# Hybrid trunk layer: state-space scan and convolution branches with residual normalised output

A Trainium2 kernel in Tile, and a series of changes to it. Each change is traced through the code, then its result is given.

The kernel normalises the input rows, transposes them on TensorE and splits them into two fp16 halves, so that each product in a projection is three fp16 matmuls accumulated in PSUM. `plan` lists the projections as items, and `body` walks them as a software pipeline: weights are loaded three items ahead, squared and scaled one or two ahead, and each item's `take` evacuates PSUM one iteration later. Generators carry the longer work: `ssd` is the state-space scan of a group, `conv31` is a 31-tap chain that `fill` and `fill_to` feed into spare VectorE time, and `layernorm_stats` follows once all chains are summed. The last 32 items project both branches into fp32 rows held in `self.acc`, and `finish` applies the final norm and stores them. Tile derives the waits between engines from tile accesses, while `manual_schedule` names TensorE, VectorE and ScalarE as the engines whose order the code sets.

## The inputs

The reference program's inputs, by name, type and shape:

~~~text
x: float32 [1, 512, 2048]
norm_w: float32 [1, 2048]
w_in: float32 [1, 2048, 12320]
ssm_conv_w: float32 [1, 4, 4096]
ssm_conv_b: float32 [1, 4096]
dt_bias: float32 [1, 32]
a_log: float32 [1, 32]
d_skip: float32 [1, 32]
ssm_norm_w: float32 [1, 2048]
conf_conv_w: float32 [1, 31, 2048]
conf_conv_b: float32 [1, 2048]
ln_w: float32 [1, 2048]
ln_b: float32 [1, 2048]
w_out: float32 [1, 4096, 2048]
final_norm_w: float32 [2048]
~~~

## The kernel

This version passes the check below.

~~~python
from contextlib import ExitStack
import numpy as np
import concourse.bass as bass
import concourse.bass_isa as bass_isa
import concourse.tile as tile
from concourse import mybir
from concourse.masks import make_identity
from concourse._compat import with_exitstack
F32 = mybir.dt.float32
F16 = mybir.dt.float16
BF16 = mybir.dt.bfloat16
I32 = mybir.dt.int32
AF = mybir.ActivationFunctionType
ALU = mybir.AluOpType
PSUM = bass.MemoryType.PSUM
DRAM = bass.MemoryType.DRAM
P = 128
S = 512
D = 2048
KT = D // P
TT = S // P
NH = 32
NG = 8
HG = NH // NG
GC = D // NG
KC = 31
EPS = 1e-5
PAIRS = (4, 2, 2, 2, 2, 2, 2, 0)
ITEM_NS = 10400.0
class Split:
    def __init__(self, hi, lo, inv):
        self.hi, self.lo, self.inv = hi, lo, inv
    def cols(self, a, b):
        return self.hi[:, a:b], self.lo[:, a:b]
class Vector:
    def __init__(self, nc):
        self.nc, self.ns = nc, 0.0
    def __getattr__(self, name):
        op = getattr(self.nc.vector, name)
        def call(out, *a, **k):
            n = 1
            for x in out.shape[1:]:
                n *= x
            self.ns += 70.0 + n * 1.05
            return op(out, *a, **k)
        return call
class Kernel:
    def __init__(self, ctx, tc, t, out):
        self.ctx, self.tc, self.nc, self.t, self.out = ctx, tc, tc.nc, t, out
        self.v = Vector(tc.nc)
        pool = self.pool
        self.const = pool("const", 1)
        self.raw = pool("raw", 3)
        self.wsp = pool("wsp", 3)
        self.big = pool("big", 1)
        self.mix = pool("mix", 1)
        self.ccp = pool("ccp", 4)
        self.wk = pool("wk", 1)
        self.tiny = pool("tiny", 4)
        self.pp = pool("pp", 4, space=PSUM)
        self.ps = pool("ps", 3, space=PSUM)
        self.pst = pool("pst", 1, space=PSUM)
        self.dram = pool("dram", 1, space=DRAM)
        self.posts, self.taps, self.turn, self.pe_later = [], [], 0, []
    def pool(self, name, bufs, **kw):
        return self.ctx.enter_context(self.tc.tile_pool(name=name, bufs=bufs, **kw))
    def small(self, name, n=1, dtype=F32):
        return self.tiny.tile([P, n], dtype, name=name)
    def th(self):
        return self.wk.tile([P, S], F32, name="th", bufs=3)
    def rsqrt(self, a, x, b):
        v = self.v
        v.tensor_single_scalar(b.bitcast(I32), x.bitcast(I32), 1, op=ALU.logical_shift_right)
        v.tensor_scalar(a.bitcast(I32), b.bitcast(I32), -1.0, float(0x5F3759DF), op0=ALU.mult, op1=ALU.add)
        for _ in range(3):
            v.scalar_tensor_tensor(b, a, -0.5, x, op0=ALU.mult, op1=ALU.mult)
            v.tensor_tensor(b, b, a, op=ALU.mult)
            v.scalar_tensor_tensor(a, b, 1.5, a, op0=ALU.add, op1=ALU.mult)
        return a
    def peak(self, s):
        m = self.small("sc_m")
        self.nc.gpsimd.partition_all_reduce(m, s, P, bass_isa.ReduceOp.max)
        return m
    def scales(self, m, bound=0, keep=None):
        v = self.v
        v.tensor_scalar_max(m, m, 2.0 ** -100)
        e = self.small("sc_e", 1, I32)
        v.tensor_scalar(e, m.bitcast(I32), 1, 0x7F800000, op0=ALU.logical_shift_right, op1=ALU.bitwise_and)
        sc = self.small("sc_s", 1, I32)
        v.tensor_scalar(sc, e, -1.0, float((205 - bound) << 23), op0=ALU.mult, op1=ALU.add)
        inv = self.const.tile([P, 1], I32, name=keep) if keep else self.small("sc_i", 1, I32)
        v.tensor_scalar(inv, e, 1.0, float((49 + bound) << 23), op0=ALU.mult, op1=ALU.add)
        return sc.bitcast(F32), inv.bitcast(F32)
    def low(self, lo, x, sc, hi):
        self.v.scalar_tensor_tensor(lo, x, sc, hi, op0=ALU.mult, op1=ALU.subtract)
    def mm(self, out, pairs):
        n = len(pairs)
        for i, (l, r) in enumerate(pairs):
            for j, (a, b) in enumerate(((l[0], r[0]), (l[0], r[1]), (l[1], r[0]))):
                self.nc.tensor.matmul(out, a, b, start=(i == 0 and j == 0), stop=(i == n - 1 and j == 2))
    def ut(self, k, a=0, b=S):
        return self.u[0][:, k, a:b], self.u[1][:, k, a:b]
    def load(self, i):
        if i != self.n_loaded or i >= len(self.items):
            return
        self.n_loaded += 1
        it = self.items[i]
        it["raw"] = []
        for ap in it["w"]:
            w = self.raw.tile([P, 2048], F32, name="raw")[:, :ap.shape[1]]
            self.nc.sync.dma_start(w, ap)
            it["raw"].append(w)
    def squares(self, i):
        if i >= len(self.items):
            return
        it = self.items[i]
        it["hi"], total = [], None
        for k, w in enumerate(it["raw"]):
            hi = self.wsp.tile([P, 2048], F16, name="w_h", bufs=4)[:, :w.shape[1]]
            s = self.small(f"sq{k}")
            self.nc.scalar.activation(hi.bitcast(BF16), w, AF.Square, accum_out=s)
            if total is not None:
                self.v.tensor_tensor(s, s, total, op=ALU.add)
            total = s
            it["hi"].append(hi)
        it["peak"] = self.peak(total)
    def scale(self, i):
        if i < len(self.items):
            self.items[i]["sc"], self.items[i]["inv"] = self.scales(self.items[i]["peak"])
    def high(self, i):
        if i < len(self.items):
            it = self.items[i]
            for w, hi in zip(it["raw"], it["hi"]):
                self.nc.scalar.activation(hi, w, AF.Copy, scale=it["sc"])
    def lows(self, i):
        if i >= len(self.items):
            return
        it = self.items[i]
        it["parts"] = []
        for w, hi in zip(it["raw"], it["hi"]):
            lo = self.wsp.tile([P, 2048], F16, name="w_l", bufs=3)[:, :w.shape[1]]
            self.low(lo, w, it["sc"], hi)
            it["parts"].append(Split(hi, lo, it["inv"]))
    def inv_of(self, it, factor=None):
        x = self.small("inv" if factor is None else f"inv{factor}")
        if factor is None:
            self.v.tensor_tensor(x, it["inv"], self.u_inv, op=ALU.mult)
        else:
            self.v.scalar_tensor_tensor(x, it["inv"], factor, self.u_inv, op0=ALU.mult, op1=ALU.mult)
        return x
    def fill(self, n=1):
        for _ in range(n):
            if not self.taps:
                return
            chain = self.taps[self.turn % min(2, len(self.taps))]
            self.turn += 1
            try:
                next(chain)
            except StopIteration:
                self.taps.remove(chain)
    def fill_to(self, ns):
        while self.taps and self.v.ns < ns:
            self.fill()
    def conv31(self, ct, gl, taps):
        v = self.v
        c = self.cc_tile(ct)
        v.tensor_scalar(c, gl, taps[:, KC - 1:KC], self.conf_b[:, ct:ct + 1], op0=ALU.mult, op1=ALU.add)
        yield
        for d in range(1, KC):
            v.scalar_tensor_tensor(c[:, d:], gl[:, :S - d], taps[:, KC - 1 - d:KC - d], c[:, d:],
                                   op0=ALU.mult, op1=ALU.add)
            if d < KC - 1:
                yield
        self.n_conv += 1
        first, last = self.n_conv == 1, self.n_conv == KT
        self.pe_later.append(lambda: self.nc.tensor.matmul(self.lnps, self.ones, c, start=first, stop=last))
    def cc_tile(self, ct):
        return self.cc[ct // 4][:, (ct % 4) * S:(ct % 4 + 1) * S]
    def constants(self):
        nc, t, c = self.nc, self.t, self.const
        self.ident = c.tile([P, P], F32, name="ident")
        make_identity(nc, self.ident)
        def load(name, shape):
            x = c.tile(shape, F32, name="c_" + name)
            nc.gpsimd.dma_start(x, t[name])
            return x
        self.norm_w = load("norm_w", [P, KT])
        self.snw = load("ssm_norm_w", [P, KT])
        rows = c.tile([P, 3, NH], F32, name="rows")
        nc.gpsimd.dma_start(rows, t["head_rows"].partition_broadcast(P))
        self.dt_bias, self.a_log, self.d_skip = (rows[:, i, :] for i in range(3))
        self.conf_w = load("conf_w", [P, KT, KC])
        self.conf_b = load("conf_b", [P, KT])
        self.conv4_w = load("conv4_w", [P, 32, 4])
        self.conv4_b = load("conv4_b", [P, 32])
        self.ln_w = load("ln_w", [P, KT])
        self.ln_b = load("ln_b", [P, KT])
        self.ones = c.tile([P, P], F32, name="ones")
        nc.gpsimd.memset(self.ones, 1.0)
        self.tri = self.wk.tile([P, GC], F32, name="xdt", bufs=2)[:, :P]
        nc.gpsimd.memset(self.tri, 1.0)
        nc.gpsimd.affine_select(out=self.tri, in_=self.tri, compare_op=ALU.is_ge, fill=0.0, base=0,
                                pattern=[[1, P]], channel_multiplier=-1)
        self.mask = c.tile([P, P], F32, name="mask")
        nc.gpsimd.memset(self.mask, 0.0)
        nc.gpsimd.affine_select(out=self.mask, in_=self.mask, compare_op=ALU.is_ge, fill=-30000.0, base=0,
                                pattern=[[1, P]], channel_multiplier=-1)
    def norm_scales(self):
        c = self.const
        j = c.tile([P, 2, KT], F32, name="sqj")
        s = c.tile([P, 2], F32, name="sqs")
        got = []
        for i, (w, bound) in enumerate(((self.norm_w, 6), (self.snw, 4))):
            self.nc.scalar.activation(j[:, i], w, AF.Square, accum_out=s[:, i:i + 1])
            sc, inv = self.scales(self.peak(s[:, i:i + 1]), bound, f"inv_n{i}")
            ws = c.tile([P, KT], F32, name=f"ws{i}")
            self.v.tensor_scalar_mul(ws, w, sc)
            got.append((ws, inv))
        (self.norm_ws, self.u_inv), (self.snws, self.y_inv) = got
    def input_norm(self):
        nc, v = self.nc, self.v
        self.u = [self.big.tile([P, KT, S], F16, name=f"big{i}") for i in range(2)]
        xs, rows, ss = [], [], self.const.tile([P, TT], F32, name="ss")
        self.load(0)
        for i in range(TT):
            x = self.ccp.tile([P, D], F32, name="cc")
            for q, eng in enumerate((nc.sync, nc.scalar)):
                eng.dma_start(x[:, q * 1024:(q + 1) * 1024], self.t["x"][i * P:(i + 1) * P, q * 1024:(q + 1) * 1024])
            xs.append(x)
        self.load(1)
        self.load(2)
        diag = self.wk.tile([P, TT, P], F32, name="m", bufs=2)
        self.norm_scales()
        self.squares(0)
        for i, x in enumerate(xs):
            junk = self.mix.tile([P, D], F16, name="mixh0")
            nc.scalar.activation(junk.bitcast(BF16), x, AF.Square, accum_out=ss[:, i:i + 1])
            if i == 0:
                self.scale(0)
                self.high(0)
                self.lows(0)
            ms = self.small("msq")
            v.tensor_scalar(ms, ss[:, i:i + 1], 1.0 / D, EPS, op0=ALU.mult, op1=ALU.add)
            r = self.rsqrt(self.small("rs1a"), ms, self.small("rs1b"))
            dg = diag[:, i, :]
            v.tensor_scalar_mul(dg, self.ident, r)
            rows.append((x, dg))
        early = 7
        banks = [(self.pp if k % 2 == 0 else self.ps).tile([P, S], F32, name="pp" if k % 2 == 0 else "ps")
                 for k in range(early)]
        def turn(ps, k, i):
            x, dg = rows[i]
            nc.tensor.matmul(ps[:, i * P:(i + 1) * P], x[:, k * P:(k + 1) * P], dg, start=True, stop=True)
        for i in range(TT - 1):
            for k in range(early):
                turn(banks[k], k, i)
        for k in range(KT):
            if k < early:
                ps = banks[k]
                turn(ps, k, TT - 1)
            else:
                ps = (self.pp if k % 2 == 0 else self.ps).tile([P, S], F32, name="pp" if k % 2 == 0 else "ps")
                for i in range(TT):
                    turn(ps, k, i)
            hi, lo = self.ut(k)
            nc.scalar.activation(hi, ps, AF.Copy, scale=self.norm_ws[:, k:k + 1])
            self.low(lo, ps, self.norm_ws[:, k:k + 1], hi)
            if k == KT // 2:
                self.squares(1)
    def project(self, it):
        it["ps"] = self.pp.tile([P, S], F32, name="pp")
        w = it["parts"][0]
        self.mm(it["ps"], [(w.cols(k * P, (k + 1) * P), self.ut(k)) for k in range(KT)])
    def project_dt(self, it):
        it["ps"] = self.pp.tile([P, S], F32, name="pp")
        w = it["parts"][0]
        for i in range(TT):
            self.mm(it["ps"][:, i * NH:(i + 1) * NH],
                    [(self.ut(k, i * P, (i + 1) * P), w.cols(k * NH, (k + 1) * NH)) for k in range(KT)])
    def project_z(self, it):
        it["ps"] = [self.pp.tile([P, S], F32, name="pp") for _ in range(2)]
        for i in range(TT):
            self.mm(it["ps"][i // 2][:, (i % 2) * GC:(i % 2 + 1) * GC],
                    [(self.ut(k, i * P, (i + 1) * P), it["parts"][k // 8].cols((k % 8) * GC, (k % 8 + 1) * GC))
                     for k in range(KT)])
    def take_dt(self, it):
        self.posts.append(self.head_tables(it))
        return
        yield
    def head_tables(self, it):
        nc, c, v = self.nc, self.const, self.v
        sh = [P, TT, NH]
        bc = lambda row: row.unsqueeze(1).broadcast_to(sh)
        flat = lambda x: x.rearrange("p t h -> p (t h)")
        room = self.wk.tile([P, 8, TT, NH], F32, name="z")
        raw, ex, q, w2, acc, dt, adt = (room[:, i] for i in range(7))
        psv = it["ps"][:, :TT * NH].rearrange("p (t h) -> p t h", t=TT)
        v.scalar_tensor_tensor(raw, psv, self.inv_of(it), bc(self.dt_bias), op0=ALU.mult, op1=ALU.add)
        nc.scalar.activation(ex, raw, AF.Abs)
        nc.scalar.activation(ex, ex, AF.Exp, scale=-1.0)
        ea = self.wk.tile([P, NH], F32, name="ea")
        nc.scalar.activation(ea, self.a_log, AF.Exp)
        v.tensor_scalar_add(q, ex, 2.0)
        v.reciprocal(q, q)
        v.tensor_tensor(q, q, ex, op=ALU.mult)
        v.tensor_tensor(w2, q, q, op=ALU.mult)
        v.tensor_scalar(acc, w2, 2.0 / 19, 2.0 / 17, op0=ALU.mult, op1=ALU.add)
        for k in (15, 13, 11, 9, 7, 5, 3, 1):
            v.tensor_tensor(acc, acc, w2, op=ALU.mult)
            v.tensor_scalar_add(acc, acc, 2.0 / k)
        v.tensor_tensor(acc, acc, q, op=ALU.mult)
        v.scalar_tensor_tensor(dt, raw, 0.0, acc, op0=ALU.max, op1=ALU.add)
        v.scalar_tensor_tensor(adt, dt, -1.0, bc(ea), op0=ALU.mult, op1=ALU.mult)
        got = []
        def sums():
            pc = self.ps.tile([P, S], F32, name="ps")
            nc.tensor.matmul(pc[:, 0:P], self.tri, flat(adt), start=True, stop=True)
            nc.tensor.matmul(pc[:, P:2 * P], self.ones, flat(adt), start=True, stop=True)
            got.append(pc)
        yield sums
        T = lambda name: c.tile(sh, F32, name=name)
        self.cum, tot = T("cum"), room[:, 7]
        v.tensor_copy(flat(self.cum), got[0][:, 0:P])
        v.tensor_copy(flat(tot), got[0][:, P:2 * P])
        self.dth, self.dcd, self.expa, self.dtot = T("dth"), T("dcd"), T("expa"), T("dtot")
        v.tensor_tensor(raw, tot, self.cum, op=ALU.subtract)
        nc.scalar.activation(raw, raw, AF.Exp)
        nc.scalar.activation(ex, self.cum, AF.Exp)
        nc.scalar.activation(self.dtot, tot, AF.Exp)
        v.tensor_scalar_mul(self.dth, dt, 0.5)
        self.dh = c.tile([P, NH], F32, name="dh")
        v.tensor_scalar_mul(self.dh, self.d_skip, 0.5)
        v.scalar_tensor_tensor(self.dcd, dt, 0.25, raw, op0=ALU.mult, op1=ALU.mult)
        v.tensor_scalar_mul(self.expa, ex, 0.5)
        self.half_ln = []
        for w in (self.ln_w, self.ln_b):
            h = c.tile([P, KT], F32, name=f"half_ln{len(self.half_ln)}")
            v.tensor_scalar_mul(h, w, 0.5)
            self.half_ln.append(h)
        def turn():
            pt = self.ps.tile([P, S], F32, name="ps")
            for i in range(TT):
                nc.tensor.transpose(pt[:NH, i * P:(i + 1) * P], self.cum[:, i, :], self.ident)
            got.append(pt)
        yield turn
        ct = self.th()[:NH]
        v.tensor_copy(ct, got[1][:NH])
        self.cum_rows = self.dram.tile([NH, S], F32, name="cum_rows")
        nc.sync.dma_start(self.cum_rows, ct)
    def conv4(self, name, ct):
        def take(it):
            nc, v, ps = self.nc, self.v, it["ps"]
            taps = self.small("taps4", 4)
            v.tensor_scalar_mul(taps, self.conv4_w[:, ct, :], self.inv_of(it))
            acc = self.wk.tile([P, S], F32, name=name, bufs=2 if name[0] == "x" else 1)
            nc.scalar.activation(acc, ps, AF.Identity, scale=taps[:, 3:4], bias=self.conv4_b[:, ct:ct + 1])
            self.fill(1)
            for d in (1, 2, 3):
                v.scalar_tensor_tensor(acc[:, d:], ps[:, :S - d], taps[:, 3 - d:4 - d], acc[:, d:],
                                       op0=ALU.mult, op1=ALU.add)
                if d < 3:
                    self.fill(1)
            yield
            th = self.th()
            nc.scalar.activation(th, acc, AF.Tanh, scale=0.5)
            yield
            v.scalar_tensor_tensor(acc, th, 1.0, acc, op0=ALU.add, op1=ALU.mult)
            self.group[name] = acc
        return take
    def take_z(self, it):
        z = self.wk.tile([P, TT, GC], F32, name="z")
        hz = self.inv_of(it, 0.5)
        ths = []
        for j in range(2):
            ths.append(self.th())
            self.nc.scalar.activation(ths[j], it["ps"][j], AF.Tanh, scale=hz)
        yield
        yield
        for j in range(2):
            self.v.scalar_tensor_tensor(z[:, 2 * j:2 * j + 2, :].rearrange("p t c -> p (t c)"), ths[j], 1.0,
                                        it["ps"][j], op0=ALU.add, op1=ALU.mult)
        self.group["z"] = (z, hz)
    def take_ca(self, it):
        self.gate = self.th()
        self.nc.scalar.activation(self.gate, it["ps"], AF.Tanh, scale=self.inv_of(it, 0.5))
        return
        yield
    def take_cv(self, ct):
        def take(it):
            if ct % 4 == 0:
                self.cc.append(self.ccp.tile([P, 4 * S], F32, name="cc"))
            taps = self.wk.tile([P, KC], F32, name="taps31", bufs=4)
            self.v.tensor_scalar_mul(taps, self.conf_w[:, ct, :], self.inv_of(it, 0.5))
            gl = self.wk.tile([P, S], F32, name="glu", bufs=4)
            self.v.scalar_tensor_tensor(gl, self.gate, 1.0, it["ps"], op0=ALU.add, op1=ALU.mult)
            self.taps.append(self.conv31(ct, gl, taps))
            return
            yield
        return take
    def ssd(self, g):
        nc, wk, v, gr = self.nc, self.wk, self.v, self.group
        x0, x1, bT, cT = gr["x0"], gr["x1"], gr["bT"], gr["cT"]
        hs = slice(g * HG, (g + 1) * HG)
        y = wk.tile([P, TT, GC], F32, name="y")
        ss = self.small("yss", TT)
        v4 = lambda ap: ap.rearrange("p (h c) -> p h c", h=HG)
        hb = lambda tab: tab.unsqueeze(2).broadcast_to([P, HG, GC // HG])
        cs = lambda c: slice(c * P, (c + 1) * P)
        st = {}
        def rows(c):
            r = wk.tile([P, HG, P], F32, name="cumb", bufs=1)
            nc.sync.dma_start(r, self.cum_rows[hs, cs(c)].partition_broadcast(P))
            st["rows"] = r
        def first(c):
            pt = self.ps.tile([P, S], F32, name="ps")
            nc.tensor.transpose(pt[:, 0:P], x0[:, cs(c)], self.ident)
            nc.tensor.transpose(pt[:, P:2 * P], x1[:, cs(c)], self.ident)
            if c < TT - 1:
                nc.tensor.transpose(pt[:, 2 * P:3 * P], bT[:, cs(c)], self.ident)
            nc.tensor.matmul(pt[:, 3 * P:], bT[:, cs(c)], cT[:, cs(c)], start=True, stop=True)
            st["pt"] = pt
        def after_first(c):
            pt, m = st["pt"], wk.tile([P, HG, P], F32, name="m", bufs=2)
            for h in range(HG):
                hh = g * HG + h
                v.scalar_tensor_tensor(m[:, h, :], st["rows"][:, h, :], self.cum[:, c, hh:hh + 1], self.mask,
                                       op0=ALU.subtract, op1=ALU.min)
            nc.scalar.activation(m, m, AF.Exp)
            if c < TT - 1:
                rows(c + 1)
            st["xdt"] = xdt = wk.tile([P, GC], F32, name="xdt", bufs=2)
            v.tensor_tensor(v4(xdt), v4(pt[:, :GC]), hb(self.dth[:, c, hs]), op=ALU.mult)
            v.tensor_tensor(v4(y[:, c, :]), v4(pt[:, :GC]), hb(self.dh[:, hs]), op=ALU.mult)
            if c < TT - 1:
                st["xdd"] = xdd = wk.tile([P, GC], F32, name="xdd")
                v.tensor_tensor(v4(xdd), v4(pt[:, :GC]), hb(self.dcd[:, c, hs]), op=ALU.mult)
                st["bt"] = bt = wk.tile([P, P], F32, name="btok")
                nc.scalar.copy(bt, pt[:, 2 * P:3 * P])
            v.scalar_tensor_tensor(m, m, 0.25, pt[:, 3 * P:].unsqueeze(1).broadcast_to([P, HG, P]),
                                   op0=ALU.mult, op1=ALU.mult)
            st["m"] = m
        def second(c):
            st["py"] = py = self.ps.tile([P, S], F32, name="ps")
            if c < TT - 1:
                st["pn"] = pn = self.ps.tile([P, S], F32, name="ps")
                nc.tensor.matmul(pn[:, :GC], st["bt"], st["xdd"], start=True, stop=True)
            if c > 0:
                nc.tensor.matmul(py[:, GC:], cT[:, cs(c)], st["prev"], start=True, stop=True)
            for h in range(HG):
                hc = slice(h * 64, (h + 1) * 64)
                nc.tensor.matmul(py[:, hc], st["m"][:, h, :], st["xdt"][:, hc], start=True, stop=True)
        def after_second(c):
            py = st["py"]
            if c < TT - 1:
                nxt = wk.tile([P, GC], F32, name="prev", bufs=2)
                if c == 0:
                    nc.scalar.copy(nxt, st["pn"][:, :GC])
                else:
                    v.tensor_tensor(v4(nxt), v4(st["prev"]), hb(self.dtot[:, c, hs]), op=ALU.mult)
                    v.tensor_tensor(nxt, nxt, st["pn"][:, :GC], op=ALU.add)
                st["prev"] = nxt
            yc = y[:, c, :]
            if c > 0:
                yo = wk.tile([P, GC], F32, name="yo")
                v.tensor_tensor(v4(yo), v4(py[:, GC:]), hb(self.expa[:, c, hs]), op=ALU.mult)
                v.tensor_tensor(yc, yc, py[:, :GC], op=ALU.add)
                v.tensor_tensor(yc, yc, yo, op=ALU.add)
            else:
                v.tensor_tensor(yc, yc, py[:, :GC], op=ALU.add)
            z, hz = gr["z"]
            v.scalar_tensor_tensor(yc, yc, hz, z[:, c, :], op0=ALU.mult, op1=ALU.mult)
            junk = wk.tile([P, GC], F32, name="yo").bitcast(BF16)
            nc.scalar.activation(junk[:, :GC], yc, AF.Square, accum_out=ss[:, c:c + 1])
        rows(0)
        yield lambda: first(0)
        for c in range(TT):
            if c > 0:
                after_second(c - 1)
            after_first(c)
            def both(c=c):
                second(c)
                if c < TT - 1:
                    first(c + 1)
            yield both
        after_second(TT - 1)
        ms = self.small("yms", TT)
        v.tensor_scalar(ms, ss, 1.0 / GC, EPS, op0=ALU.mult, op1=ALU.add)
        r = self.rsqrt(self.small("rs4a", TT), ms, self.small("rs4b", TT))
        for c in range(TT):
            v.tensor_scalar_mul(y[:, c, :], y[:, c, :], r[:, c:c + 1])
        st["out"] = []
        def turn():
            for j in range(2):
                ps = self.ps.tile([P, S], F32, name="ps")
                for c in range(TT):
                    nc.tensor.transpose(ps[:, cs(c)], y[:, c, j * P:(j + 1) * P], self.ident)
                st["out"].append(ps)
        yield turn
        for j, ps in enumerate(st["out"]):
            kt = g * 2 + j
            m = self.mixed[kt // 4]
            sl = slice((kt % 4) * S, (kt % 4 + 1) * S)
            nc.scalar.activation(m.hi[:, sl], ps, AF.Copy, scale=self.snws[:, kt:kt + 1])
            self.low(m.lo[:, sl], ps, self.snws[:, kt:kt + 1], m.hi[:, sl])
    def layernorm_stats(self):
        nc, v = self.nc, self.v
        mu = self.wk.tile([P, S], F32, name="mu")
        nc.scalar.activation(mu, self.lnps, AF.Copy, scale=1.0 / D)
        vps = self.pst.tile([P, S], F32, name="pst")
        for q in range(4):
            sqs = []
            for ct in range(4 * q, 4 * q + 4):
                c = self.cc_tile(ct)
                v.tensor_tensor(c, c, mu, op=ALU.subtract)
                sq = self.wk.tile([P, S], F32, name="glu", bufs=4)
                nc.scalar.activation(sq, c, AF.Square)
                sqs.append(sq)
            def sums(q=q, sqs=sqs):
                for j, sq in enumerate(sqs):
                    nc.tensor.matmul(vps, self.ones, sq, start=(q == 0 and j == 0), stop=(q == 3 and j == 3))
            yield sums
        ms = self.th()
        v.tensor_scalar(ms, vps, 1.0 / D, EPS, op0=ALU.mult, op1=ALU.add)
        self.rstd = self.rsqrt(self.wk.tile([P, S], F32, name="mu"), ms, self.th())
    def take_cg(self, ct):
        def take(it):
            nc, v, wk = self.nc, self.v, self.wk
            c = self.cc_tile(ct)
            hg, qg = self.inv_of(it, 0.5), self.inv_of(it, 0.25)
            v.tensor_tensor(c, c, self.rstd, op=ALU.mult)
            tg, tv = self.th(), self.th()
            nc.scalar.activation(tg, it["ps"], AF.Tanh, scale=hg)
            lv = wk.tile([P, S], F32, name="glu", bufs=4)
            nc.scalar.activation(lv, c, AF.Identity, scale=self.ln_w[:, ct:ct + 1], bias=self.ln_b[:, ct:ct + 1])
            nc.scalar.activation(tv, c, AF.Tanh, scale=self.half_ln[0][:, ct:ct + 1],
                                 bias=self.half_ln[1][:, ct:ct + 1])
            v.scalar_tensor_tensor(tg, tg, 1.0, it["ps"], op0=ALU.add, op1=ALU.mult)
            yield
            yield
            v.scalar_tensor_tensor(lv, tv, 1.0, lv, op0=ALU.add, op1=ALU.mult)
            v.scalar_tensor_tensor(c, lv, qg, tg, op0=ALU.mult, op1=ALU.mult)
            if ct % 4 == 3:
                self.done.append(ct // 4)
        return take
    def split_conv(self):
        p = self.done.pop(0)
        nc, wk = self.nc, self.wk
        if p == 0:
            hi = wk.tile([P, 4 * S], F16, name="z")
            lo = wk.tile([P, 4 * S], F16, name="y")
        else:
            both = self.ccp.tile([P, 4 * S], F32, name="cc").bitcast(F16)
            hi, lo = both[:, :4 * S], both[:, 4 * S:]
        s = self.small("sqc")
        nc.scalar.activation(hi.bitcast(BF16), self.cc[p], AF.Square, accum_out=s)
        sc, inv = self.scales(self.peak(s), 0, f"inv_c{p}")
        nc.scalar.activation(hi, self.cc[p], AF.Copy, scale=sc)
        self.low(lo, self.cc[p], sc, hi)
        self.mixed[4 + p] = Split(hi, lo, inv)
    def project_out(self, d, p):
        def go(it):
            if d == 0 and p == 0:
                self.start_output()
            m, w = self.mixed[p], it["parts"][0]
            it["ps"] = []
            for i in range(TT):
                if p % 2 == 0:
                    ps = self.pp.tile([P, S], F32, name="pp")
                elif i < 3:
                    ps = self.ps.tile([P, S], F32, name="ps")
                else:
                    ps = self.pst.tile([P, S], F32, name="pst")
                self.mm(ps, [(m.cols(k * S + i * P, k * S + (i + 1) * P), w.cols(k * S, (k + 1) * S))
                             for k in range(4)])
                it["ps"].append(ps)
        return go
    def start_output(self):
        nc = self.nc
        self.acc = [self.big.tile([P, 2, D], F32, name=f"big{i}") for i in range(2)]
        for i in range(TT):
            nc.sync.dma_start(self.row(i), self.t["x"][i * P:(i + 1) * P, :])
        self.oss = self.const.tile([P, TT, 4], F32, name="oss")
    def row(self, i):
        return self.acc[i // 2][:, i % 2, :]
    def take_out(self, d, p):
        def take(it):
            nc, v = self.nc, self.v
            ds = slice(d * S, (d + 1) * S)
            sc = self.small("osc")
            v.tensor_tensor(sc, it["inv"], self.mixed[p].inv, op=ALU.mult)
            if d == 0 and p == 7:
                self.fw = self.ccp.tile([P, D], F32, name="cc")
                nc.gpsimd.dma_start(self.fw, self.t["final_norm_w"].partition_broadcast(P))
            for i in range(TT):
                row = self.row(i)[:, ds]
                v.scalar_tensor_tensor(row, it["ps"][i], sc, row, op0=ALU.mult, op1=ALU.add)
                if p == 7:
                    junk = self.wk.tile([P, GC], F32, name="yo").bitcast(BF16)
                    nc.scalar.activation(junk, row, AF.Square, accum_out=self.oss[:, i, d:d + 1])
                if p == 7 and d == 3:
                    self.finish(i)
            return
            yield
        return take
    def finish(self, i):
        nc, v, row = self.nc, self.v, self.row(i)
        s2, ms = self.small("f_s", 2), self.small("f_v")
        v.tensor_tensor(s2, self.oss[:, i, 0:2], self.oss[:, i, 2:4], op=ALU.add)
        v.tensor_tensor(ms, s2[:, 0:1], s2[:, 1:2], op=ALU.add)
        v.tensor_scalar(ms, ms, 1.0 / D, EPS, op0=ALU.mult, op1=ALU.add)
        r = self.rsqrt(self.small("rs1a"), ms, self.small("rs1b"))
        for q, eng in enumerate((nc.sync, nc.scalar)):
            qs = slice(q * 1024, (q + 1) * 1024)
            v.scalar_tensor_tensor(row[:, qs], row[:, qs], r, self.fw[:, qs], op0=ALU.mult, op1=ALU.mult)
            eng.dma_start(self.out[i * P:(i + 1) * P, qs], row[:, qs])
    def plan(self):
        t = self.t
        items = []
        def add(w, pe, take, units=1, start=None):
            items.append({"w": w, "pe": pe, "take": take, "units": units, "start": start})
        blk = lambda i: [t["w_blk"][i]]
        ct0 = 0
        for g, pairs in enumerate(PAIRS):
            ct0 += pairs
            for ct in range(ct0 - pairs, ct0):
                add(blk(48 + ct), self.project, self.take_ca)
                if ct == 0:
                    add([t["w_dt"]], self.project_dt, self.take_dt, 0.5)
                add(blk(32 + ct), self.project, self.take_cv(ct))
            add(blk(2 * g), self.project, self.conv4("x0", 2 * g))
            add(blk(2 * g + 1), self.project, self.conv4("x1", 2 * g + 1))
            add(blk(16 + g), self.project, self.conv4("bT", 16 + g))
            add(blk(24 + g), self.project, self.conv4("cT", 24 + g))
            add([t["w_z"][g, 0], t["w_z"][g, 1]], self.project_z, self.take_z, 2, lambda g=g: self.ssd(g))
        for ct in range(KT):
            add(blk(64 + ct), self.project, self.take_cg(ct))
        for d in range(4):
            for p in range(8):
                add([t["w_o"][d, p]], self.project_out(d, p), self.take_out(d, p))
        self.items, self.n_loaded = items, 0
    def run(self):
        self.plan()
        self.group, self.cc, self.done, self.mixed = {}, [], [], [None] * 8
        self.constants()
        E = mybir.EngineType
        with self.tc.manual_schedule(engines={E.PE, E.DVE, E.Activation}):
            self.body()
    def body(self):
        self.input_norm()
        for i in range(4):
            self.mixed[i] = Split(self.mix.tile([P, 4 * S], F16, name=f"mixh{i}"),
                                  self.mix.tile([P, 4 * S], F16, name=f"mixl{i}"), self.y_inv)
        self.lnps = self.pst.tile([P, S], F32, name="pst")
        take, stats, self.n_conv = iter(()), False, 0
        for i, it in enumerate(self.items):
            self.v.ns = 0.0
            self.scale(i + 1)
            next(take, None)
            self.high(i + 1)
            next(take, None)
            self.lows(i + 1)
            next(take, None)
            for _ in take:
                pass
            self.load(i + 3)
            self.squares(i + 2)
            if it["start"]:
                self.posts.append(it["start"]())
            later, self.pe_later = self.pe_later, []
            for post in list(self.posts):
                self.fill(1)
                got = next(post, None)
                if got is None:
                    self.posts.remove(post)
                else:
                    later.append(got)
            if self.done and len(self.cc) == 4 and not self.posts:
                self.split_conv()
            self.fill_to(ITEM_NS * it["units"])
            if self.n_conv == KT and not self.pe_later and not stats:
                stats = True
                self.posts.append(self.layernorm_stats())
            it["pe"](it)
            for go in later:
                go()
            take = it["take"](it)
            it.pop("raw", None)
        for _ in take:
            pass
@with_exitstack
def hybrid_trunk_kernel(ctx, tc, tensors, out):
    Kernel(ctx, tc, tensors, out).run()
def _layout(inp):
    a = {k: np.asarray(v) for k, v in inp.items()}
    c = np.ascontiguousarray
    w = a["w_in"][0].reshape(KT, P, -1)
    cols = lambda lo, n: w[:, :, lo:lo + n]
    def blocks(lo, n):
        b = cols(lo, n * P).reshape(KT, P, n, P)
        return b.transpose(2, 1, 0, 3).reshape(n, P, KT * P)
    lay = {"x": c(a["x"][0])}
    lay["w_blk"] = c(np.concatenate([blocks(2048, 32), blocks(6176, 48)], axis=0))
    z = cols(0, D).reshape(2, KT // 2, P, NG, GC)
    lay["w_z"] = c(z.transpose(3, 0, 2, 1, 4).reshape(NG, 2, P, 2048))
    lay["w_dt"] = c(cols(6144, NH).transpose(1, 0, 2).reshape(P, KT * NH))
    o = a["w_out"][0].reshape(8, 4, P, 4, S)
    lay["w_o"] = c(o.transpose(3, 0, 2, 1, 4).reshape(4, 8, P, 4 * S))
    chan = lambda v: c(v.reshape(-1, P).T)
    lay["norm_w"] = chan(a["norm_w"][0])
    lay["conv4_w"] = c(a["ssm_conv_w"][0].reshape(4, 32, P).transpose(2, 1, 0))
    lay["conv4_b"] = chan(a["ssm_conv_b"][0])
    lay["conf_w"] = c(a["conf_conv_w"][0].reshape(KC, KT, P).transpose(2, 1, 0))
    lay["conf_b"] = chan(a["conf_conv_b"][0])
    lay["ln_w"] = chan(a["ln_w"][0])
    lay["ln_b"] = chan(a["ln_b"][0])
    lay["ssm_norm_w"] = chan(a["ssm_norm_w"][0])
    lay["head_rows"] = c(np.stack([a["dt_bias"][0], a["a_log"][0], a["d_skip"][0]]))
    lay["final_norm_w"] = c(a["final_norm_w"])
    return lay
def kernel(**inputs):
    import concourse.bacc as bacc
    from concourse.bass_utils import run_bass_kernel_spmd
    nc = bacc.Bacc("TRN2", target_bir_lowering=False, num_devices=1)
    lay = _layout(inputs)
    arrays, aps = {}, {}
    for name, arr in lay.items():
        arrays[f"in_{name}"] = arr
        aps[name] = nc.dram_tensor(f"in_{name}", arr.shape, mybir.dt.from_np(arr.dtype), kind="ExternalInput").ap()
    out = nc.dram_tensor("out", (S, D), F32, kind="ExternalOutput").ap()
    with tile.TileContext(nc) as tc:
        hybrid_trunk_kernel(tc, aps, out)
    r = run_bass_kernel_spmd(nc, [arrays], core_ids=[0])
    return r.results[0]["out"].reshape(1, S, D)
~~~

## The check

Each version is built for the chip and then run in the instruction-level simulator with its race detector on. The run must end, and the outputs must be finite and agree with the reference within bounds. A version can fail by a data race (a PSUM bank conflict among them), a semaphore race, a deadlock, NaN or inf, wrong values, a read of memory that it has not written, or a refusal by the build. The simulator fills memory that was never written with NaN and refuses most reads of bytes that still belong to an earlier tile. Tile gives a tile its slot at its first write; tiles of one tag take their slots in the order in which the code first writes them, while other ready work may be reordered; a deadlock over slots is found when the kernel is built.

## Change 1, to the kernel above

~~~diff
--- before.py
+++ after.py
@@ -587,7 +587,7 @@
             nc, v = self.nc, self.v
             ds = slice(d * S, (d + 1) * S)
             sc = self.small("osc")
-            v.tensor_tensor(sc, it["inv"], self.mixed[p].inv, op=ALU.mult)
+            nc.gpsimd.tensor_tensor(sc, it["inv"], self.mixed[p].inv, op=ALU.mult)
             if d == 0 and p == 7:
                 self.fw = self.ccp.tile([P, D], F32, name="cc")
                 nc.gpsimd.dma_start(self.fw, self.t["final_norm_w"].partition_broadcast(P))
@@ -599,6 +599,15 @@
                     nc.scalar.activation(junk, row, AF.Square, accum_out=self.oss[:, i, d:d + 1])
                 if p == 7 and d == 3:
                     self.finish(i)
+            if d > 0 and p == 0:
+                for i in range(TT):
+                    row = self.row(i)[:, (d - 1) * S:d * S]
+                    v.tensor_tensor(row, row, self.fw[:, (d - 1) * S:d * S], op=ALU.mult)
+            if d == 3 and p == 0:
+                self.part = self.const.tile([P, TT], F32, name="part")
+                v.tensor_tensor(self.part, self.oss[:, :, 0], self.oss[:, :, 1], op=ALU.add)
+                v.tensor_tensor(self.part, self.part, self.oss[:, :, 2], op=ALU.add)
+                v.tensor_scalar(self.part, self.part, 1.0 / D, EPS, op0=ALU.mult, op1=ALU.add)
             return
             yield
         return take
~~~

The change computes sc in take_out on GpSimd, multiplies a finished 512-column slice of the output rows by self.fw one column block later, and sums three columns of self.oss into a new tile self.part. Two things are to be checked: whether each Square into self.oss reads its slice before self.fw scales it, and whether every stored column has been multiplied by self.fw exactly once.

For slice `d`, the `AF.Square` into `self.oss[:, i, d:d + 1]` is issued in the `take` of `p == 7`. The new `v.tensor_tensor(row, row, self.fw[:, (d - 1) * S:d * S], op=ALU.mult)` touches that slice one item later, in block `d + 1` at `p == 0`. Both address the same `self.acc` tile, so the write waits for the earlier read, and `self.oss` sums unscaled rows. `self.fw` is loaded in block 0, and its first reader in block 1 waits for that DMA. `sc` is a `[P, 1]` product in SBUF, and its VectorE readers wait for GpSimd.

The new loop runs for `d` = 1, 2 and 3, which covers columns 0 to 1535. `finish` is untouched: for `q` = 0 and 1 it multiplies `row[:, qs]` by `r` and by `self.fw[:, qs]`, columns 0 to 2047. Columns 1536 to 2047 receive the weight once, and columns 0 to 1535 receive it twice.

`self.part` is written and never read, so nothing compensates. Three quarters of every stored row carry the square of the final norm weight.

Verdict: it gives wrong values.

Result: the version gave wrong values.

~~~text
output 0 (1, 512, 2048): relative error 5.947e+00 (under 2e-2 is asked for); farthest at (0, 453, 451): -327.4129333496094 for -37.963157653808594
~~~

## Change 2, to the kernel above

~~~diff
--- before.py
+++ after.py
@@ -120,7 +120,7 @@
             s = self.small(f"sq{k}")
             self.nc.scalar.activation(hi.bitcast(BF16), w, AF.Square, accum_out=s)
             if total is not None:
-                self.v.tensor_tensor(s, s, total, op=ALU.add)
+                self.nc.gpsimd.tensor_tensor(s, s, total, op=ALU.add)
             total = s
             it["hi"].append(hi)
         it["peak"] = self.peak(total)
@@ -144,9 +144,9 @@
     def inv_of(self, it, factor=None):
         x = self.small("inv" if factor is None else f"inv{factor}")
         if factor is None:
-            self.v.tensor_tensor(x, it["inv"], self.u_inv, op=ALU.mult)
+            self.nc.gpsimd.tensor_tensor(x, it["inv"], self.u_inv, op=ALU.mult)
         else:
-            self.v.scalar_tensor_tensor(x, it["inv"], factor, self.u_inv, op0=ALU.mult, op1=ALU.mult)
+            self.nc.gpsimd.tensor_scalar(x, it["inv"], self.u_inv, factor, op0=ALU.mult, op1=ALU.mult)
         return x
     def fill(self, n=1):
         for _ in range(n):
@@ -164,7 +164,7 @@
     def conv31(self, ct, gl, taps):
         v = self.v
         c = self.cc_tile(ct)
-        v.tensor_scalar(c, gl, taps[:, KC - 1:KC], self.conf_b[:, ct:ct + 1], op0=ALU.mult, op1=ALU.add)
+        self.nc.scalar.activation(c, gl, AF.Identity, scale=taps[:, KC - 1:KC], bias=self.conf_b[:, ct:ct + 1])
         yield
         for d in range(1, KC):
             v.scalar_tensor_tensor(c[:, d:], gl[:, :S - d], taps[:, KC - 1 - d:KC - d], c[:, d:],
~~~

The change moves the running sum in squares and the products in inv_of from VectorE to GpSimd, and makes the first write of c in conv31 a ScalarE Identity activation. Two things are to be checked: whether the activation writes all of c before the first scalar_tensor_tensor accumulates into it, and whether each inv_of tile, hz included, keeps its slot until its last reader is done.

`c` is 512 columns wide and `gl` is `[P, S]`, so the Identity activation writes every column that the 30 later steps touch as `c[:, d:]`. The Trainium skill's page "ScalarE: Activation LUTs" gives an ACTIVATE as `func(scale * in + bias)`, which is the multiply and add it replaces. The first accumulation reads `c` and therefore waits for ScalarE, whose inputs `gl`, `taps` and `self.conf_b` are all written by earlier code.

The factors 0.5 and 0.25 are powers of two, so the reordered product in `inv_of` is unchanged, and each reader waits for GpSimd's write. The tag `inv0.5` has four slots. `hz` is last read in `after_second(TT - 1)`, five iterations after `project_z`. By then at most four more tiles have been made, by two `take_ca` and two `take_cv` or, after the last group, by four `take_cg`. `hz` keeps its slot, since release waits for every reader. The first of the four has one reader, a Tanh coded three iterations earlier, so the last one takes a freed slot and never waits for `hz`.

Verdict: it passes the check.

Result: the version passed the check.

## Change 3, to the kernel above

~~~diff
--- before.py
+++ after.py
@@ -77,19 +77,29 @@
             v.tensor_tensor(b, b, a, op=ALU.mult)
             v.scalar_tensor_tensor(a, b, 1.5, a, op0=ALU.add, op1=ALU.mult)
         return a
+    def rsqrt1(self, x):
+        v = self.v
+        a, b, h = self.small("rs_a"), self.small("rs_b"), self.small("rs_h")
+        v.tensor_single_scalar(b.bitcast(I32), x.bitcast(I32), 1, op=ALU.logical_shift_right)
+        v.tensor_scalar_mul(h, x, -0.5)
+        v.tensor_scalar(a.bitcast(I32), b.bitcast(I32), -1.0, float(0x5F3759DF), op0=ALU.mult, op1=ALU.add)
+        for _ in range(3):
+            v.tensor_scalar(b, a, a, h, op0=ALU.mult, op1=ALU.mult)
+            v.tensor_scalar(a, b, 1.5, a, op0=ALU.add, op1=ALU.mult)
+        return a
     def peak(self, s):
         m = self.small("sc_m")
         self.nc.gpsimd.partition_all_reduce(m, s, P, bass_isa.ReduceOp.max)
+        self.nc.gpsimd.tensor_scalar_max(m, m, 2.0 ** -100)
         return m
     def scales(self, m, bound=0, keep=None):
-        v = self.v
-        v.tensor_scalar_max(m, m, 2.0 ** -100)
+        g = self.nc.gpsimd
         e = self.small("sc_e", 1, I32)
-        v.tensor_scalar(e, m.bitcast(I32), 1, 0x7F800000, op0=ALU.logical_shift_right, op1=ALU.bitwise_and)
+        self.v.tensor_scalar(e, m.bitcast(I32), 1, 0x7F800000, op0=ALU.logical_shift_right, op1=ALU.bitwise_and)
         sc = self.small("sc_s", 1, I32)
-        v.tensor_scalar(sc, e, -1.0, float((205 - bound) << 23), op0=ALU.mult, op1=ALU.add)
+        g.tensor_scalar(sc, e, -1.0, float((205 - bound) << 23), op0=ALU.mult, op1=ALU.add)
         inv = self.const.tile([P, 1], I32, name=keep) if keep else self.small("sc_i", 1, I32)
-        v.tensor_scalar(inv, e, 1.0, float((49 + bound) << 23), op0=ALU.mult, op1=ALU.add)
+        g.tensor_scalar(inv, e, 1.0, float((49 + bound) << 23), op0=ALU.mult, op1=ALU.add)
         return sc.bitcast(F32), inv.bitcast(F32)
     def low(self, lo, x, sc, hi):
         self.v.scalar_tensor_tensor(lo, x, sc, hi, op0=ALU.mult, op1=ALU.subtract)
~~~

The change adds a function rsqrt1, moves the clamp of m from scales into peak on GpSimd, and computes sc and inv on GpSimd while e stays on VectorE. Two things are to be checked: whether GpSimd's tensor_scalar on the int32 tile e yields the exact bit patterns for sc and inv, and whether every m reaching scales has been clamped before e is taken from it.

`e` is `m` shifted right by one and masked with `0x7F800000`, which leaves h × 2^23 with h half the biased exponent. The clamp at 2^-100 makes h at least 13, and a finite `m` makes it at most 127. The Trainium skill's page "GPSIMD Engine Reference" says that the ordinary elementwise path computes in fp32. The constants are also multiples of 2^23. With `bound` 0, 4 or 6, `sc` has a factor from 72 to 192 and `inv` one from 62 to 182. Eight-bit factors fit the fp32 significand and the results stay below 2^31, so both bit patterns are exact.

`scale` passes `self.items[i]["peak"]`, which `squares` sets from `self.peak(total)`. `norm_scales` and `split_conv` pass `self.peak` directly. Every `m` therefore goes through `tensor_scalar_max` in `peak`. That op works in place on the tile that `partition_all_reduce` wrote, and VectorE reads the same tile for `e`, so tile dependencies order all three. An item's `m` lives from one iteration to the next, within four slots. `rsqrt1` has no caller.

Verdict: it passes the check.

Result: the version passed the check.

## Change 4, to the kernel above

~~~diff
--- before.py
+++ after.py
@@ -25,7 +25,6 @@
 GC = D // NG
 KC = 31
 EPS = 1e-5
-PAIRS = (4, 2, 2, 2, 2, 2, 2, 0)
 ITEM_NS = 10400.0
 class Split:
     def __init__(self, hi, lo, inv):
@@ -163,6 +162,8 @@
             self.fill()
     def conv31(self, ct, gl, taps):
         v = self.v
+        if ct % 4 == 0:
+            self.cc.append(self.ccp.tile([P, 4 * S], F32, name="cc"))
         c = self.cc_tile(ct)
         v.tensor_scalar(c, gl, taps[:, KC - 1:KC], self.conf_b[:, ct:ct + 1], op0=ALU.mult, op1=ALU.add)
         yield
@@ -171,9 +172,8 @@
                                    op0=ALU.mult, op1=ALU.add)
             if d < KC - 1:
                 yield
-        self.n_conv += 1
-        first, last = self.n_conv == 1, self.n_conv == KT
-        self.pe_later.append(lambda: self.nc.tensor.matmul(self.lnps, self.ones, c, start=first, stop=last))
+        self.pe_later.append(lambda: self.nc.tensor.matmul(self.lnps, self.ones, c, start=(ct == 0),
+                                                           stop=(ct == KT - 1)))
     def cc_tile(self, ct):
         return self.cc[ct // 4][:, (ct % 4) * S:(ct % 4 + 1) * S]
     def constants(self):
@@ -197,7 +197,7 @@
         self.ln_b = load("ln_b", [P, KT])
         self.ones = c.tile([P, P], F32, name="ones")
         nc.gpsimd.memset(self.ones, 1.0)
-        self.tri = self.wk.tile([P, GC], F32, name="xdt", bufs=2)[:, :P]
+        self.tri = c.tile([P, P], F32, name="tri")
         nc.gpsimd.memset(self.tri, 1.0)
         nc.gpsimd.affine_select(out=self.tri, in_=self.tri, compare_op=ALU.is_ge, fill=0.0, base=0,
                                 pattern=[[1, P]], channel_multiplier=-1)
@@ -229,7 +229,6 @@
             xs.append(x)
         self.load(1)
         self.load(2)
-        diag = self.wk.tile([P, TT, P], F32, name="m", bufs=2)
         self.norm_scales()
         self.squares(0)
         for i, x in enumerate(xs):
@@ -242,7 +241,7 @@
             ms = self.small("msq")
             v.tensor_scalar(ms, ss[:, i:i + 1], 1.0 / D, EPS, op0=ALU.mult, op1=ALU.add)
             r = self.rsqrt(self.small("rs1a"), ms, self.small("rs1b"))
-            dg = diag[:, i, :]
+            dg = self.wk.tile([P, P], F32, name="diag", bufs=4)
             v.tensor_scalar_mul(dg, self.ident, r)
             rows.append((x, dg))
         early = 7
@@ -319,7 +318,7 @@
             got.append(pc)
         yield sums
         T = lambda name: c.tile(sh, F32, name=name)
-        self.cum, tot = T("cum"), room[:, 7]
+        self.cum, tot = T("cum"), T("tot")
         v.tensor_copy(flat(self.cum), got[0][:, 0:P])
         v.tensor_copy(flat(tot), got[0][:, P:2 * P])
         self.dth, self.dcd, self.expa, self.dtot = T("dth"), T("dcd"), T("expa"), T("dtot")
@@ -352,7 +351,7 @@
             nc, v, ps = self.nc, self.v, it["ps"]
             taps = self.small("taps4", 4)
             v.tensor_scalar_mul(taps, self.conv4_w[:, ct, :], self.inv_of(it))
-            acc = self.wk.tile([P, S], F32, name=name, bufs=2 if name[0] == "x" else 1)
+            acc = self.wk.tile([P, S], F32, name=name)
             nc.scalar.activation(acc, ps, AF.Identity, scale=taps[:, 3:4], bias=self.conv4_b[:, ct:ct + 1])
             self.fill(1)
             for d in (1, 2, 3):
@@ -387,8 +386,6 @@
         yield
     def take_cv(self, ct):
         def take(it):
-            if ct % 4 == 0:
-                self.cc.append(self.ccp.tile([P, 4 * S], F32, name="cc"))
             taps = self.wk.tile([P, KC], F32, name="taps31", bufs=4)
             self.v.tensor_scalar_mul(taps, self.conf_w[:, ct, :], self.inv_of(it, 0.5))
             gl = self.wk.tile([P, S], F32, name="glu", bufs=4)
@@ -469,7 +466,7 @@
                 v.tensor_tensor(yc, yc, py[:, :GC], op=ALU.add)
             z, hz = gr["z"]
             v.scalar_tensor_tensor(yc, yc, hz, z[:, c, :], op0=ALU.mult, op1=ALU.mult)
-            junk = wk.tile([P, GC], F32, name="yo").bitcast(BF16)
+            junk = wk.tile([P, S], BF16, name="junk")
             nc.scalar.activation(junk[:, :GC], yc, AF.Square, accum_out=ss[:, c:c + 1])
         rows(0)
         yield lambda: first(0)
@@ -595,7 +592,7 @@
                 row = self.row(i)[:, ds]
                 v.scalar_tensor_tensor(row, it["ps"][i], sc, row, op0=ALU.mult, op1=ALU.add)
                 if p == 7:
-                    junk = self.wk.tile([P, GC], F32, name="yo").bitcast(BF16)
+                    junk = self.wk.tile([P, S], BF16, name="junk")
                     nc.scalar.activation(junk, row, AF.Square, accum_out=self.oss[:, i, d:d + 1])
                 if p == 7 and d == 3:
                     self.finish(i)
@@ -619,10 +616,8 @@
         def add(w, pe, take, units=1, start=None):
             items.append({"w": w, "pe": pe, "take": take, "units": units, "start": start})
         blk = lambda i: [t["w_blk"][i]]
-        ct0 = 0
-        for g, pairs in enumerate(PAIRS):
-            ct0 += pairs
-            for ct in range(ct0 - pairs, ct0):
+        for g in range(NG):
+            for ct in (2 * g, 2 * g + 1):
                 add(blk(48 + ct), self.project, self.take_ca)
                 if ct == 0:
                     add([t["w_dt"]], self.project_dt, self.take_dt, 0.5)
@@ -651,7 +646,7 @@
             self.mixed[i] = Split(self.mix.tile([P, 4 * S], F16, name=f"mixh{i}"),
                                   self.mix.tile([P, 4 * S], F16, name=f"mixl{i}"), self.y_inv)
         self.lnps = self.pst.tile([P, S], F32, name="pst")
-        take, stats, self.n_conv = iter(()), False, 0
+        n, take, stats = len(self.items), iter(()), False
         for i, it in enumerate(self.items):
             self.v.ns = 0.0
             self.scale(i + 1)
@@ -677,7 +672,7 @@
             if self.done and len(self.cc) == 4 and not self.posts:
                 self.split_conv()
             self.fill_to(ITEM_NS * it["units"])
-            if self.n_conv == KT and not self.pe_later and not stats:
+            if len(self.cc) == 4 and not self.taps and not stats and i > 2 and not self.pe_later:
                 stats = True
                 self.posts.append(self.layernorm_stats())
             it["pe"](it)
~~~

The change gives every group two convolution pairs, moves cc allocation into conv31, replaces n_conv with tests on ct, self.cc and self.taps, and rearranges several tiles and buffer counts. Two things are to be checked: whether layernorm_stats is posted only after all KT chains have been summed into self.lnps, and whether single slots for x0 and x1 are free when the next group's conv4 writes them.

`conv31` now appends to `self.cc` when chain 0, 4, 8 or 12 starts, so `len(self.cc) == 4` holds from chain 12 on. Chains 14 and 15 enter `self.taps` only in group 7's `take_cv`. From `take_cv(13)` to `take_cv(14)` lie seven iterations with eight `ITEM_NS` budgets, 83,200 ns. Other VectorE work takes about 43,000 of it, and chains 12 and 13 are 62 steps of about 600 ns, or 37,000. `self.taps` and `self.pe_later` empty, and `layernorm_stats` is posted with 14 of 16 chains summed.

Its `vps` needs the one `pst` slot, which `self.lnps` holds until chains 14 and 15 have added to it. Those matmuls stand behind the `vps` matmuls in TensorE's order. The four `sq` tiles await the `vps` matmuls and hold all four `glu` slots, so chain 14's `gl` cannot be written and the circle closes. `mu` would also be incomplete, but the build stops first.

`x0` and `x1` are last read in `first(TT - 1)`, three iterations after `project_z`. The next writes come six and seven after, so those slots are free.

Verdict: it deadlocks.

Result: the version deadlocked.

~~~text
DeadlockException: Deadlock detected!
Tile big0_10624 (needed by I-10626, InstDMACopy from kernel.py::578) is waiting for a slot of tag 'big0' (without tag= or offset=, a tile's tag is its name) of pool 'big' (bufs=1); all of that tag's slots are held by big0_125.
Tile big1_10625 (needed by I-10628, InstDMACopy from kernel.py::578) is waiting for a slot of tag 'big1' (without tag= or offset=, a tile's tag is its name) of pool 'big' (bufs=1); all of that tag's slots are held by big1_126.
Tile cumb_8214 (needed by I-8215, InstDMACopy from kernel.py::409) is waiting for a slot of tag 'cumb' (without tag= or offset=, a tile's tag is its name) of pool 'wk' (bufs=1); all of that tag's slots are held by cumb_8083.
[cut]
~~~

## Change 5, to the kernel above

~~~diff
--- before.py
+++ after.py
@@ -351,7 +351,7 @@
         def take(it):
             nc, v, ps = self.nc, self.v, it["ps"]
             taps = self.small("taps4", 4)
-            v.tensor_scalar_mul(taps, self.conv4_w[:, ct, :], self.inv_of(it))
+            nc.gpsimd.tensor_scalar_mul(taps, self.conv4_w[:, ct, :], self.inv_of(it))
             acc = self.wk.tile([P, S], F32, name=name, bufs=2 if name[0] == "x" else 1)
             nc.scalar.activation(acc, ps, AF.Identity, scale=taps[:, 3:4], bias=self.conv4_b[:, ct:ct + 1])
             self.fill(1)
@@ -390,7 +390,7 @@
             if ct % 4 == 0:
                 self.cc.append(self.ccp.tile([P, 4 * S], F32, name="cc"))
             taps = self.wk.tile([P, KC], F32, name="taps31", bufs=4)
-            self.v.tensor_scalar_mul(taps, self.conf_w[:, ct, :], self.inv_of(it, 0.5))
+            self.nc.gpsimd.tensor_scalar_mul(taps, self.conf_w[:, ct, :], self.inv_of(it, 0.5))
             gl = self.wk.tile([P, S], F32, name="glu", bufs=4)
             self.v.scalar_tensor_tensor(gl, self.gate, 1.0, it["ps"], op0=ALU.add, op1=ALU.mult)
             self.taps.append(self.conv31(ct, gl, taps))
@@ -487,7 +487,7 @@
         v.tensor_scalar(ms, ss, 1.0 / GC, EPS, op0=ALU.mult, op1=ALU.add)
         r = self.rsqrt(self.small("rs4a", TT), ms, self.small("rs4b", TT))
         for c in range(TT):
-            v.tensor_scalar_mul(y[:, c, :], y[:, c, :], r[:, c:c + 1])
+            nc.scalar.activation(y[:, c, :], y[:, c, :], AF.Copy, scale=r[:, c:c + 1])
         st["out"] = []
         def turn():
             for j in range(2):
~~~

The change moves the scaling of the tap tables taps4 and taps31 from VectorE to GpSimd, and the scaling of y by r at the end of ssd from VectorE to ScalarE. Two things are to be checked: whether each taps tile is written before conv4 or conv31 reads it and keeps its slot until the last tap, and whether the transposes in turn read y only after its in-place scaling.

`taps4` is written by GpSimd and read in the same `take`: by the Identity activation as `taps[:, 3:4]` and by three VectorE steps. Each reader waits for the write, and the tag has four slots for tiles that live within one `take`. `taps31` is read by its own chain from the first step to `d` = 30, and release waits for that last read. It also has four slots. `fill` picks `self.taps[self.turn % min(2, len(self.taps))]`, so a chain's first step is issued only when at most one older chain is unfinished. Of the four preceding `taps31` tiles, at least three then have their last reads earlier in VectorE's order, so GpSimd's write gets a slot without waiting on its own chain. In the kernel above VectorE itself made this write with the same four slots, so the reads that free its slot stand before it in VectorE's order, and moving work off `self.v` gives `fill_to` no fewer steps per item.

`r` comes from `ss`, which holds all four Square results, so every Square has read `y` before the scaling starts. Each activation reads and writes the same `y[:, c, :]` elements, with `r[:, c:c + 1]` as its scale. `turn` is yielded afterwards and its transposes read the same `y` tile, so TensorE waits for ScalarE's writes.

Verdict: it passes the check.

Result: the version passed the check.
